# A change to a kernel

A Trainium2 kernel in raw Bass. Each change is traced through the code before it is run; then its result is given, and at the end why.

## The inputs

From the reference program:

~~~python
D_MODEL = 1024
BATCH = 1
SEQ = 512
DEPTH = 2
N_MIXERS = 2
N_A = (DEPTH + 1) // 2
N_B = DEPTH // 2
HG_EXPAND = 128
HG_HEADS = D_MODEL // 128
HG_FDIM = HG_HEADS * HG_EXPAND
HG_VDIM = D_MODEL // HG_HEADS
HG_CHUNK = 64
FOX_HEAD_DIM = 64
FOX_HEADS = D_MODEL // FOX_HEAD_DIM
FOX_BLOCK = 128
D_FF = 4 * D_MODEL
N_MOD = 6
EPS = 1e-6
kernel_name = "hybrid_hgrn2_fox_adaln_block"
_drawn_inputs = setup_inputs
def setup_inputs(seed: int = 0) -> dict:
    key = jax.random.key(seed)
    ks = jax.random.split(key, 20)
    D, F = D_MODEL, HG_FDIM
    nrm = jax.random.normal
    return {
        "x": nrm(ks[0], (BATCH, SEQ, D), jnp.float32),
        "c": nrm(ks[1], (BATCH, D), jnp.float32),
        "w_mod": nrm(ks[2], (DEPTH, D, N_MOD * D), jnp.float32) * (0.5 * D ** -0.5),
        "b_mod": nrm(ks[3], (DEPTH, N_MOD * D), jnp.float32) * 0.02,
        "norm1_w": 1.0 + 0.05 * nrm(ks[4], (DEPTH, D), jnp.float32),
        "norm2_w": 1.0 + 0.05 * nrm(ks[5], (DEPTH, D), jnp.float32),
        "hg_w_in": nrm(ks[6], (N_A, D, 2 * F + 2 * D), jnp.float32) * D ** -0.5,
        "hg_w_out": nrm(ks[7], (N_A, D, D), jnp.float32) * D ** -0.5,
        "hg_lb": 0.5 * nrm(ks[8], (DEPTH + 1, F), jnp.float32),
        "hg_gn_w": 1.0 + 0.05 * nrm(ks[9], (N_A, HG_VDIM), jnp.float32),
        "fox_w_in": nrm(ks[10], (N_B, D, 4 * D + FOX_HEADS), jnp.float32) * D ** -0.5,
        "fox_b_f": jax.random.uniform(ks[11], (N_B, FOX_HEADS), jnp.float32, 1.0, 4.0),
        "fox_qn_w": 1.0 + 0.05 * nrm(ks[12], (N_B, FOX_HEAD_DIM), jnp.float32),
        "fox_kn_w": 1.0 + 0.05 * nrm(ks[13], (N_B, FOX_HEAD_DIM), jnp.float32),
        "fox_w_out": nrm(ks[14], (N_B, D, D), jnp.float32) * D ** -0.5,
        "mlp_w1": nrm(ks[15], (DEPTH, D, D_FF), jnp.float32) * D ** -0.5,
        "mlp_w2": nrm(ks[16], (DEPTH, D_FF, D), jnp.float32) * D_FF ** -0.5,
        "final_w": 1.0 + 0.05 * nrm(ks[17], (D,), jnp.float32),
    }
def setup_inputs(seed=0):
    import zlib
    import numpy as np
    out = dict(_drawn_inputs(seed))
    spreads = {}
    factors = {'norm1_w': 3.949,
     'hg_lb': 8.0,
     'hg_gn_w': 4.854,
     'fox_qn_w': 21.494,
     'fox_kn_w': 8.0,
     'norm2_w': 4.5}
    for name, (base, spread) in spreads.items():
        noise = np.random.default_rng([zlib.crc32(name.encode()), seed]).standard_normal(out[name].shape)
        drawn = base * np.exp(spread * noise) if base else spread * noise
        out[name] = __import__('jax').numpy.asarray(drawn.astype(out[name].dtype))
    for name, factor in factors.items():
        out[name] = (out[name] * factor).astype(out[name].dtype)
    return out
~~~

## The kernel

This version passes the check below. Parts that the changes do not touch are left out, as marked.

~~~python
import numpy as np
import concourse.bass as bass
import concourse.mybir as mybir
from concourse.alu_op_type import AluOpType as ALU
from contextlib import ExitStack
F32 = mybir.dt.float32
F32R = mybir.dt.float32r
BF16 = mybir.dt.bfloat16
U8 = mybir.dt.uint8
ACT = mybir.ActivationFunctionType
AX = mybir.AxisListType
P = 128
T = 512
TT = T // P
D = 1024
KT = D // P
EPS = 1e-6
HEADS = 16
DH = 64
# ... lines 20 to 24 left out
HALF = FF // 2 // P
Q_IN, Q_OUT, Q_MLP = 0, 8, 10
LAYER_QUADS = 26
QUADS = 2 * LAYER_QUADS
C_N1, C_N2, C_FIN, C_LB, C_GN, C_QN, C_KN, C_BF, C_BMOD = 0, 16, 32, 40, 64, 65, 66, 67, 68
C_C = C_BMOD + 96
C_ALL = C_C + 8
# ... lines 32 to 38 stand in the diff
        def sem(name):
            return keep.enter_context(nc.semaphore(name))
        def sb(name, shape, dt, ctx=keep):
            return ctx.enter_context(nc.sbuf_tensor(name, shape, dt))
        x = sb("x", [P, KT, T], F32)
        raw = sb("raw", [P, 4, D], F32)
        whi = sb("whi", [P, 4, D], F32R)
        wlo = sb("wlo", [P, 4, D], F32R)
        par = sb("par", [P, C_ALL], F32)
        mod = sb("mod", [P, 96], F32)
        gain = sb("gain", [P, 4 * KT], F32)
# ... lines 50 to 56 stand in the diff
        causal = sb("causal", [P, P], BF16)
        mhalf = sb("mhalf", [P, 32], F32)
        ssq = sb("ssq", [P, 64], F32)
        rst = sb("rst", [P, 64], F32)
        den = sb("den", [P, 64], F32)
        meand = sb("meand", [P, 2], F32)
        scr = [sb(f"scr{i}", [P, T], F32) for i in range(2)]
        sqb = sb("sqb", [P, T], F32)
        acc = sb("acc", [P, T], F32)
        layer0 = ExitStack()
        mring = sb("mring", [P, 2, D], F32, layer0)
        cb = sb("cb", [P, D], F32, layer0)
# ... lines 69 to 72 left out
        h0 = [sb(n, [P, KT, T], F32R, hg) for n in ("h0hi", "h0lo")]
        head0 = ExitStack()
        modf = sb("modf", [P, 2 * KT, D], F32, head0)
        xn = sb("xn", [P, KT, T], F32, head0)
        head0.close()
        hq, hk, hf = (sb(n, [P, 2 * GH, T], F32, hg) for n in ("hq", "hk", "hf"))
        hv = sb("hv", [P, TT, T], F32, hg)
        hgate = sb("hgate", [P, GH, T], F32, hg)
        adiag = sb("adiag", [P, GH, T], F32, hg)
        y0 = [sb(n, [P, KT, T], F32R, hg) for n in ("y0hi", "y0lo")]
        hg.close()
        mlp0 = ExitStack()
        h1 = [sb(n, [P, KT, T], F32R, mlp0) for n in ("h1hi", "h1lo")]
        a0 = [sb(n, [P, HALF, T], F32R, mlp0) for n in ("a0hi", "a0lo")]
# ... lines 87 to 91 left out
        h2 = [sb(n, [P, KT, T], F32R, fox) for n in ("h2hi", "h2lo")]
        qkt = [sb(n, [P, TT, GW], F32, fox) for n in ("qt", "kt")]
        qk_hi = [sb(n, [P, 2, T], F32R, fox) for n in ("qhi", "khi")]
        qk_lo = [sb(n, [P, 2, T], F32R, fox) for n in ("qlo", "klo")]
        vt = sb("vt", [P, TT, 2 * GW], F32, fox)
        gs = sb("gs", [P, 2, T], F32, fox)
        ot = sb("ot", [P, TT, GW], F32, fox)
        prob = sb("prob", [P, 2, T], F32, fox)
        pT = sb("pT", [P, 2, T], F32, fox)
        fb = sb("fb", [P, 2 * FH, T], F32, fox)
        y1 = [sb(n, [P, KT, T], F32R, fox) for n in ("y1hi", "y1lo")]
        fox.close()
        mlp1 = ExitStack()
        a1 = [sb(n, [P, HALF, T], F32R, mlp1) for n in ("a1hi", "a1lo")]
# ... lines 106 to 112 stand in the diff
        x_in = [sem(f"x_in{i}") for i in range(4)]
        par_in, wf_in = sem("par_in"), sem("wf_in")
        modf_in = [sem(f"modf_in{i}") for i in range(2 * KT)]
        mod_in = [sem(f"mod_in{i}") for i in range(2)]
        mod_used = sem("mod_used")
        mod_set = sem("mod_set")
        consts = sem("consts")
# ... lines 120 to 126 stand in the diff
        ac = sem("ac")
        lb_mx, lb_ex = sem("lb_mx"), sem("lb_ex")
        x_sq, x_upd = sem("x_sq"), sem("x_upd")
# ... lines 130 to 136 stand in the diff
        lvl, sel, qup, kup, kread = (sem(n) for n in ("lvl", "sel", "qup", "kup", "kread"))
        off, o_pe, o_ev = (sem(n) for n in ("off", "o_pe", "o_ev"))
        g_sum, g_var, g_rst, g_bc = (sem(n) for n in ("g_sum", "g_var", "g_rst", "g_bc"))
        hgo = sem("hgo")
        y_t, y_hi, y_lo = (sem(n) for n in ("y_t", "y_hi", "y_lo"))
        ff_r, ff_sq, ff_hi, ff_lo = (sem(n) for n in ("ff_r", "ff_sq", "ff_hi", "ff_lo"))
        f_w, f_wl, f_pe, f_ln, f_out, f_dram = (
# ... lines 144 to 155 left out
        TH = T // 2
        NORM0_BANKS = ps[2:4]
# ... lines 158 to 160 left out
        ADD_AT = {1: 0, 2: 9, 3: 16, 4: 25}
        SUMS_BANK = {1: (0, 6), 2: (2, 3), 3: (0, 6), 4: (2, 3)}
        SPREAD_BANK = {1: (4, 5), 2: (2, 3), 3: (4, 5), 4: (2, 3)}
# ... lines 164 to 175 left out
        def t_buf(th, k):
            i = (KT * th + k) % 4
            return scr[i // 2][:, part(i % 2)]
        UNITS = FH * TT
# ... lines 180 to 209 left out
        V, S, G, PE = nc.vector, nc.scalar, nc.gpsimd, nc.tensor
# ... lines 211 to 214 left out
        def cols(t, i):
            return t[:, P * i:P * (i + 1)]
# ... lines 217 to 223 left out
        def _(sp):
            sp.dma_start(par[:, :], params).then_inc(par_in, 16)
            for i in range(4):
                sp.dma_start(x[:, 2 * i:2 * i + 2, :], x_t[:, 2 * i:2 * i + 2, :]).then_inc(x_in[i], 16)
            def first_rows(m):
                sp.dma_start(modf[:, m, :], mod_rows[m]).then_inc(modf_in[m], 16)
# ... lines 230 to 243 left out
            for j in range(4):
                sp.wait_ge(w_lo, j + 1)
                weight(1, j)
                if j < 2:
                    sp.dma_start(mring[:, j, :], mod_rows[16 + j]).then_inc(mod_in[j], 16)
# ... lines 249 to 272 left out
        def _(act):
            def hi_ahead(quad, j):
                act.wait_ge(pe_blk, quad * 4 + j + 1)
                act.wait_ge(raw_in[j], quad * 16 + 32)
                S.activation(whi[:, j, :], raw[:, j, :], ACT.Copy).then_inc(w_hi, 1)
            def upper(n, th, first, end, h, shift):
                for k in range(first, end):
                    act.wait_ge(h_t, h_at(n, th, k))
                    S.activation(h[0][:, k, part(th)], t_buf(th, k), ACT.Identity,
                                 bias=mod[:, shift + k:shift + k + 1]).then_inc(h_hi, 1)
            def square(n, upd, i, add, t, cols_, dst):
                act.wait_ge(x_upd, upd)
                act.wait_ge(x_acc, add)
                S.activation(dst[:, cols_], x[:, t, cols_], ACT.Square).then_inc(x_sq, 1)
            def square_half(n, th, t):
                r, full_ = (0, 4) if from_w_out(n) else (2, 6)
                upd = UPD_AT[r + 3 * (n > 2)] + full_ + (KT - full_) * th + t - full_ + 1
                add = ADD_AT[n] + full_ - 1 + (KT - full_ - 1) * th + t - full_
                square(n, upd, 0, add, t, part(th), sqb)
            act.wait_ge(par_in, 16)
            S.activation(csil[:, :], par[:, C_C:C_C + KT], ACT.Silu).then_inc(cact, 1)
            act.wait_ge(lb_mx, 1)
            S.activation(lbc[:, 24:48], lbc[:, 0:24], ACT.Exp).then_inc(lb_ex, 1)
            for i in range(4):
                act.wait_ge(x_in[i], 16)
                if i >= 2:
                    act.wait_ge(add0, i - 1)
                S.activation(scr[i % 2][:, :], x[:, 2 * i, :], ACT.Square).then_inc(sq0, 1)
            act.wait_ge(c_bc, 1)
            for i in range(2):
                S.activation(cb[:, T * i:T * i + T], ps[i][:, :], ACT.Copy).then_inc(cb_in, 1)
            def first_hi(j):
                act.wait_ge(raw_in[j], 16)
# ... lines 306 to 312 stand in the diff
                S.activation(scr[k % 2][:, :], xn[:, k, :], ACT.Identity, scale=gain[:, k:k + 1],
                             bias=mod[:, SH1 + k:SH1 + k + 1]).then_inc(h_32, 1)
                act.wait_ge(h_32, k + 1)
                S.activation(h0[0][:, k, :], scr[k % 2][:, :], ACT.Copy).then_inc(h_hi, 1)
            first_hi(0)
            first_hi(1)
# ... lines 319 to 321 left out
            for k in range(1, KT):
                if k >= SCALES:
                    m = KT + k
                    act.wait_ge(scale_mul, k - SCALES + 1)
                    S.activation(modf[:, m, :], modf[:, m, :], ACT.Copy,
                                 accum_out=mod[:, m:m + 1]).then_inc(scale_sum, 1)
                upper_0(k)
            def hg_dense(s, b):
                n = 6 + 8 * s + b
                g, j = s + 1, b % 2
                at = 2 * (g % 2) + j
# ... lines 333 to 335 left out
                if b < 2:
                    S.activation(hgate[:, j, :], ps[6 + j][:, :], ACT.Silu).then_inc(ev_g, 1)
                elif b < 4:
                    if g >= 2:
                        act.wait_ge(y_t, 2 * (g - 2) + 2)
                    S.activation(hq[:, at, :], ps[4 + j][:, :], ACT.Silu).then_inc(ev_q, 1)
                elif b < 6:
                    S.activation(hf[:, at, :], ps[6 + j][:, :], ACT.Sigmoid)
                    S.activation(hk[:, at, :], ps[6 + j][:, :], ACT.Sigmoid, scale=-1.0).then_inc(ev_f, 1)
                elif b == 7:
                    for i in range(2):
                        S.activation(hv[:, 2 * i:2 * i + 2, GW * (g % 2):GW * (g % 2) + GW],
                                     ps[(4 if g else 2) + i][:, :].rearrange("p (t v) -> p t v", v=GW), ACT.Copy).then_inc(ev_v, 1)
                if s >= 0 or b >= 6:
                    hi_ahead(n // 4, n % 4)
            def hg_core(s, slot):
                p0 = 2 * (s % 2)
                if slot == 9:
                    for j in range(GH):
                        act.wait_ge(lvl, 20 * s + 18 + 2)
                        S.activation(hf[:, p0 + j, :], ps[j][:, :], ACT.Copy)
                        S.activation(hk[:, p0 + j, 256:512], ps[2][:, 256 * j:256 * j + 256], ACT.Copy).then_inc(off, 1)
                elif slot == 10:
                    for j in range(GH):
                        act.wait_ge(o_pe, 2 * s + j + 1)
                        S.activation(hk[:, p0 + j, :], ps[3 - j][:, :], ACT.Square)
                        S.activation(hq[:, p0 + j, :], ps[3 - j][:, :], ACT.Copy).then_inc(o_ev, 1)
                elif slot == 12:
                    for j in range(GH):
                        act.wait_ge(y_t, 2 * s + j + 1)
                        S.activation(y0[0][:, 2 * s + j, :], scr[j][:, :], ACT.Copy).then_inc(y_hi, 1)
# ... lines 367 to 414 left out
            def mlp(layer, a, h, shift):
                base = layer * LAYER_QUADS + Q_MLP
                for half in range(2):
                    with act.Fori(0, 4) as q:
                        for j in range(4):
                            act.wait_ge(pe_blk, (q + base + 8 * half) * 4 + j + 1)
# ... lines 421 to 423 left out
                            S.activation(scr[j % 2][:, :], ps[j][:, :], ACT.Relu).then_inc(ff_r, 1)
                            hi_ahead(q + base + 8 * half, j)
                            act.wait_ge(ff_sq, ff_n + 1)
                            S.activation(tile(a[0], q * 4 + j), scr[j % 2][:, :], ACT.Copy).then_inc(ff_hi, 1)
                    if layer == 0 and half:
                        act.wait_ge(wf_in, 16)
                        S.activation(wfs[0][:, :], wf[:, :], ACT.Copy).then_inc(f_w, 1)
# ... lines 431 to 441 left out
            def fox_evict(s, b):
                n = 4 * L + 6 + 8 * s + b
                g = s + 1
                what, j, bank = dense_of(s, b)
                act.wait_ge(pe_blk, n + 1)
                if what == "g":
                    S.activation(gs[:, j, :], ps[bank + j][:, :], ACT.Copy).then_inc(fx_g, 1)
                elif what in "qk" and j:
                    w = "qk".index(what)
                    for i in range(2):
# ... lines 452 to 457 left out
                        S.activation(qkt[w][:, 2 * i:2 * i + 2, :],
                                     ps[bank + i][:, :].rearrange("p (t v) -> p t v", v=GW),
                                     ACT.Copy).then_inc(fx_q, 1)
                elif what == "v" and j:
                    for i in range(2):
                        S.activation(vt[:, 2 * i:2 * i + 2, GW * (g % 2):GW * (g % 2) + GW],
                                     ps[bank + i][:, :].rearrange("p (t v) -> p t v", v=GW), ACT.Copy).then_inc(fx_v, 1)
# ... lines 465 to 467 left out
            def exponents(s, u):
# ... lines 469 to 472 left out
                S.activation(prob[:, u % 2, 0:n], scr[u % 2][:, 0:n], ACT.Exp, scale=-1.0,
                             bias=small[:, c:c + 1], accum_out=den[:, c:c + 1]).then_inc(s_p, 1)
            def gates(s):
                act.wait_ge(fx_g, 2 * s + 2)
                S.activation(gs[:, :, :], gs[:, :, :], ACT.Sigmoid).then_inc(f_gate, 1)
            def turned_out(s, f, w):
                act.wait_ge(f_tr, turns_done(s, f, w))
                S.activation(qk_hi[w][:, f, :], ps[turn_bank(s, f, w)][:, :], ACT.Copy,
                             scale=(qkw[:, 0:1], par[:, C_KN:C_KN + 1])[w]).then_inc(f_te, 1)
            def y_upper(s):
                for f in range(2):
                    act.wait_ge(fy_t, 2 * s + f + 1)
                    S.activation(y1[0][:, 2 * s + f, :], (acc, sqb)[f][:, :], ACT.Copy).then_inc(fy_hi, 1)
# ... lines 486 to 489 left out
            S.activation(gs[:, 0, :], ps[0][:, :], ACT.Abs, bias=par[:, C_BF:C_BF + 1]).then_inc(ac, 1)
            act.wait_ge(ac, 1)
            S.activation(gs[:, 0, :], gs[:, 0, :], ACT.Exp, scale=-1.0).then_inc(ac, 1)
            act.wait_ge(ac, 2)
            S.activation(gs[:, 0, :], gs[:, 0, :], ACT.Ln, bias=1.0).then_inc(f_ln, 1)
# ... lines 495 to 530 left out
        def _(pool):
# ... lines 532 to 569 left out
            def root(ready, ready_at, n, done, at=0):
                pool.wait_ge(ready, ready_at)
                G.tensor_tensor(rst[:, at:at + n], ssq[:, at:at + n], mhalf[:, 0:n], ALU.pow).then_inc(done, 1)
# ... lines 573 to 580 left out
            pool.wait_ge(cb_in, 2)
            for k in range(SCALES, KT):
                pool.wait_ge(modf_in[KT + k], 16)
                G.tensor_tensor(modf[:, KT + k, :], modf[:, KT + k, :], cb[:, :], ALU.mult).then_inc(scale_mul, 1)
            for s in range(GROUPS):
                p0 = 2 * (s % 2)
                for slot in range(len(ENDS[s])):
                    if 1 <= slot < SPLITS - 1:
                        m = 1 << (slot - 1)
                        shape = [P, T // (2 * m), m]
                        for j in range(GH):
# ... lines 592 to 595 left out
                            G.tensor_tensor(kv[:, :, 0, :], kv[:, :, 0, :], tv[:, :, 1, 0:1].broadcast_to(shape),
                                            ALU.mult).then_inc(kup if last else kread, 1)
                            if not last:
                                pool.wait_ge(kread, 14 * s + 2 * (slot - 1) + j + 1)
                                pool.wait_ge(qup, 18 * s + 2 * slot + j + 1)
                                G.tensor_tensor(tv[:, :, 0, 0], tv[:, :, 0, 0], tv[:, :, 1, 0],
                                                ALU.mult).then_inc(kup, 1)
                    if slot == 11:
                        root(g_var, s + 1, 4 * GH, g_rst)
            def half_root(n, th):
                root(n_var, norm_at(n, th), 2, n_rst, 2 * th)
# ... lines 607 to 617 left out
        def _(pe):
# ... lines 619 to 621 left out
            def product(out, w, k, hh, first, last):
                wh, wl = whi[:, w, P * k:P * k + P], wlo[:, w, P * k:P * k + P]
                PE.matmul(out, wh, hh[0], start=first, stop=False)
                PE.matmul(out, wh, hh[1], start=False, stop=False)
                return PE.matmul(out, wl, hh[0], start=False, stop=last)
            def feature_block(quad, j, bank, h, k0=0, first=True, last=True):
                split(quad, j)
                for k in range(KT):
                    mm = product(ps[bank][:, :], j, k, [h[0][:, k0 + k, :], h[1][:, k0 + k, :]],
                                 first and k == 0, last and k == KT - 1)
                mm.then_inc(pe_blk, 1)
# ... lines 633 to 641 left out
            def spread_c():
                pe.wait_ge(cact, 1)
                for k in range(KT):
                    mm = PE.matmul(cols(ps[k // 4], k % 4), csil[:, k:k + 1].broadcast_to([P, P]), ident[:, :],
                                   start=True, stop=True)
                mm.then_inc(c_bc, 1)
            def norm_0():
# ... lines 649 to 660 stand in the diff
                for t in range(TT):
# ... lines 662 to 676 stand in the diff
                pe.wait_ge(x_sq, squares_at(n, th))
                for i in range(2):
                    PE.matmul(bank[:, i:i + 1], cols(acc, 2 * th + i), meand[:, 0:1], start=i == 0, stop=False,
                              skip_group_check=True)
                for i in range(2):
                    mm = PE.matmul(bank[:, i:i + 1], cols(sqb, 2 * th + i), meand[:, 0:1], start=False, stop=True,
                                   skip_group_check=True)
                mm.then_inc(n_sum, 1)
            def spread(n, th):
                bank = ps[SPREAD_BANK[n][th]]
                pe.wait_ge(n_rst, norm_at(n, th))
                if from_w_out(n) and th == 0:
                    pe.wait_ge(x_upd, UPD_AT[3 * (n > 2)] + 9)
                for i in range(2):
                    mm = PE.matmul(cols(bank, i), rst[:, 2 * th + i:2 * th + i + 1].broadcast_to([P, P]), ident[:, :],
                                   start=True, stop=True)
                mm.then_inc(n_bc, 1)
# ... lines 694 to 703 stand in the diff
                for k in range(4 * half, 4 * half + 4):
                    mm = product(ps[bank][:, :], n % 4, k, [h[0][:, k, :], h[1][:, k, :]], k == 0, k == KT - 1)
                    if between is not None and k == 4 * half + 1:
                        between()
                if half:
                    mm.then_inc(pe_blk, 1)
            def quarter_token(n, quarter, bank, h, between=None):
# ... lines 711 to 713 left out
                for k in (2 * quarter, 2 * quarter + 1):
                    w0 = slice(GW * (k % 4), GW * (k % 4) + GW)
                    for t in range(TT):
                        o = ps[bank + t // 2][:, GW * (t % 2):GW * (t % 2) + GW]
                        hh, hl = cols(h[0][:, k, :], t), cols(h[1][:, k, :], t)
                        PE.matmul(o, hh, whi[:, j, w0], start=k == 0 and t % 2 == 0, stop=False, skip_group_check=True)
                        PE.matmul(o, hl, whi[:, j, w0], start=False, stop=False, skip_group_check=True)
                        mm = PE.matmul(o, hh, wlo[:, j, w0], start=False, stop=k == KT - 1, skip_group_check=True)
# ... lines 722 to 725 left out
            def hg_half(s, i):
                b, half = i // 2, i % 2
                n, g, j = 6 + 8 * s + b, s + 1, b % 2
                if half == 0:
                    if b < 2:
                        pe.wait_ge(ev_f, 2 * s + j + 1)
                    elif b < 4 and g:
                        pe.wait_ge(ev_v, 2 * (g - 1) + 2)
                    elif b in (4, 5) and g:
                        pe.wait_ge(ev_g, 2 * s + j + 1)
                    elif b == 6 and g:
                        pe.wait_ge(ev_q, 2 * g + 2)
                if b < 6:
# ... lines 739 to 745 stand in the diff
                    if k == 0:
                        split(0, j)
# ... lines 748 to 755 stand in the diff
                p0 = 2 * (s % 2)
                for j in range(GH):
                    kk, qq = hk[:, p0 + j, :], hq[:, p0 + j, :]
                    if slot < SPLITS:
                        lv = slot
                        if lv == 0:
# ... lines 762 to 772 left out
                        if lv == 0:
                            for t in range(TT):
                                mm = PE.matmul(cols(ps[j], t), cols(kk, t), cols(qq, t), start=True, stop=True)
                        elif lv == MASKED - 1:
                            m = P // 2
                            for t in range(TT):
                                mm = PE.matmul(ps[j][0:m, P * t + m:P * t + P], kk[:, P * t:P * t + m],
                                               qq[:, P * t + m:P * t + P], start=True, stop=True)
                        elif lv < MASKED - 1:
                            m = 1 << (lv - 1)
                            for t in range(TT):
                                mm = PE.matmul(second_halves(cols(ps[j], t), m), cols(kk, t),
                                               second_halves(cols(qq, t), m), start=True, stop=True)
                        elif lv == 8:
                            PE.matmul(cols(ps[j], 0), cols(kk, 0), cols(qq, 1), start=True, stop=True)
                            mm = PE.matmul(cols(ps[j], 3), cols(kk, 2), cols(qq, 3), start=True, stop=True)
                        else:
                            PE.matmul(ps[j][:, 128:384], cols(kk, 0), qq[:, 256:512], start=True, stop=True)
                            mm = PE.matmul(ps[2][:, 256 * j:256 * j + 256], cols(kk, 1), qq[:, 256:512],
                                           start=True, stop=True)
                        mm.then_inc(lvl, 1)
                    elif slot == 10:
                        pe.wait_ge(off, 2 * s + GH)
                        o, at = ps[3 - j], p0 + j
                        v = [hv[:, t, P * at:P * at + P] for t in range(TT)]
                        f_, k_ = hf[:, at, :], hk[:, at, :]
                        parts = [(0, P, v[0], cols(adiag[:, j, :], 0)), (P, T, v[0], f_[:, 0:384]),
                                 (256, T, v[1], k_[:, 256:512]), (384, T, v[2], f_[:, 384:512])]
                        parts += [(P * t, P * t + P, v[t], cols(adiag[:, j, :], t)) for t in range(1, TT)]
                        for i, (a, b, lhs, rhs) in enumerate(parts):
                            mm = PE.matmul(o[:, a:b], lhs, rhs, start=i == 0, stop=i == len(parts) - 1,
                                           skip_group_check=True)
                        mm.then_inc(o_pe, 1)
                    elif slot == 11:
# ... lines 807 to 850 left out
            def mlp(layer, h, a, n):
                base = layer * LAYER_QUADS + Q_MLP
                for half in range(2):
# ... lines 854 to 870 left out
                    with pe.Fori(first, 4) as q:
                        for j in range(4):
                            pe.wait_ge(ff_r, q * 4 + (32 * layer + 16 * half + j - 3))
                            feature_block(q + base + 8 * half, j, j, h)
                    with pe.Fori(0, 4 - half) as q:
                        for j in range(4):
                            if j % 2 == 0:
                                pe.wait_ge(x_upd, q * 2 + (UPD_AT[3 * layer + 1 + half] + j // 2 - 1))
                            if j < 2:
                                pe.wait_ge(ff_lo, 32 * layer + 16 * half + KT * (j + 1))
# ... lines 881 to 896 left out
            def fox_half(s, i, between=None):
                b, half = i // 2, i % 2
                n, g = 4 * L + 6 + 8 * s + b, s + 1
                what, j, bank = dense_of(s, b)
# ... lines 901 to 919 left out
            def turn(s, f, w):
                bank = ps[turn_bank(s, f, w)]
# ... lines 922 to 937 left out
            def scores(s, pair):
# ... lines 939 to 950 left out
                for b in range(2):
                    PE.matmul(ps[3 * b][:, n - P:n], identb[:, :], causal[:, :],
                              start=False, stop=True, skip_group_check=True).then_inc(s_pe, 1)
# ... lines 954 to 1023 left out
            for s in range(GROUPS):
                for u in range(UNITS):
                    if u % 2 and u + 1 < UNITS:
                        scores(s, (u + 1) // 2)
                    elif u % 2 and s + 1 < GROUPS:
# ... lines 1029 to 1033 left out
                    elif s and u == 0:
# ... lines 1035 to 1056 left out
            sums(4, 1)
            spread(4, 1)
        @block.vector
        def _(dve):
            chain = [0]
            def link(ins):
                chain[0] += 1
                ins.then_inc(dv, 1)
                dve.wait_ge(dv, chain[0])
# ... lines 1066 to 1072 stand in the diff
                                ALU.subtract).then_inc(h_lo, 1)
            def variance(n, th):
                dve.wait_ge(n_sum, norm_at(n, th))
                eps_var(ps[SUMS_BANK[n][th]][:, 0:2], 2, 2 * th).then_inc(n_var, 1)
            def normed_tokens(n, th, first, end, h, shift):
                if first == 0:
                    dve.wait_ge(n_bc, norm_at(n, th))
                for k in range(first, end):
                    if KT * th + k >= 4:
                        dve.wait_ge(h_lo, h_at(n, th, k) - 4)
                    V.scalar_tensor_tensor(out=t_buf(th, k), in0=x[:, k, part(th)],
                                           scalar=gain[:, KT * n + k:KT * n + k + 1],
                                           in1=ps[SPREAD_BANK[n][th]][:, 0:TH], op0=ALU.mult, op1=ALU.mult).then_inc(h_t, 1)
                for k in range(first, end):
                    dve.wait_ge(h_hi, h_at(n, th, k))
                    V.scalar_tensor_tensor(out=h[1][:, k, part(th)], in0=t_buf(th, k),
                                           scalar=mod[:, shift + k:shift + k + 1],
                                           in1=h[0][:, k, part(th)].bitcast(F32), op0=ALU.add,
                                           op1=ALU.subtract).then_inc(h_lo, 1)
            def modulation(mq, j):
# ... lines 1093 to 1096 left out
                V.tensor_tensor_reduce(out=mring[:, s, :], in0=mring[:, s, :], in1=cb[:, :], scale=1.0, scalar=0.0,
                                       op0=ALU.mult, op1=ALU.add, accum_out=dots[:, j:j + 1]).then_inc(mod_used, 1)
                if j == 3:
                    dve.wait_ge(mod_used, mq * 4 + 4)
                    V.tensor_copy(mod[:, bass.ds(mq * 4 + 16, 4)], dots[:, :]).then_inc(mod_set, 1)
# ... lines 1102 to 1106 left out
            def add_bias(lo_, hi_):
                link(V.tensor_tensor(mod[:, lo_:hi_], mod[:, lo_:hi_], par[:, C_BMOD + lo_:C_BMOD + hi_], ALU.add))
            def gains(i, norm_col, scale_col):
                link(V.scalar_tensor_tensor(out=gain[:, KT * i:KT * i + KT], in0=mod[:, scale_col:scale_col + KT],
                                            scalar=1.0, in1=par[:, norm_col:norm_col + KT],
                                            op0=ALU.add, op1=ALU.mult))
# ... lines 1113 to 1116 left out
            lb = [par[:, C_LB + KT * i:C_LB + KT * i + KT] for i in range(3)]
            link(V.tensor_tensor(small[:, 0:8], lb[0], lb[1], ALU.max))
            link(V.tensor_tensor(small[:, 8:16], small[:, 0:8], lb[2], ALU.max))
            for i in range(3):
                ins = V.tensor_tensor(lbc[:, KT * i:KT * i + KT], lb[i], small[:, 8:16], ALU.subtract)
            ins.then_inc(lb_mx, 1)
            V.tensor_scalar(qkw[:, :], par[:, C_QN:C_QN + 1], DH ** -0.5, None, ALU.mult)
            dve.wait_ge(lb_ex, 1)
            link(V.tensor_tensor(small[:, 0:8], lbc[:, 32:40], lbc[:, 40:48], ALU.add))
            link(V.tensor_tensor(small[:, 8:16], small[:, 0:8], lbc[:, 24:32], ALU.add))
            link(V.reciprocal(small[:, 16:24], small[:, 8:16]))
            V.tensor_tensor(lbc[:, 0:8], lbc[:, 24:32], small[:, 16:24], ALU.mult)
            link(V.tensor_tensor(lbc[:, 8:16], small[:, 0:8], small[:, 16:24], ALU.mult))
            V.tensor_scalar(small[:, 24:32], par[:, C_BMOD + SC1:C_BMOD + SC1 + KT], 1.0, None, ALU.add)
            for i in range(4):
                dve.wait_ge(x_in[i], 16)
# ... lines 1133 to 1193 stand in the diff
            def hg_dense(s, b):
                n, g, j = 6 + 8 * s + b, s + 1, b % 2
                if b in (4, 5):
                    at = 2 * (g % 2) + j
                    dve.wait_ge(ev_f, 2 * g + j + 1)
                    c = 2 * g + j
                    V.tensor_scalar(hf[:, at, :], hf[:, at, :], lbc[:, 8 + c:9 + c], lbc[:, c:c + 1],
                                    ALU.mult, ALU.add)
                    V.tensor_scalar(hk[:, at, :], hk[:, at, :], lbc[:, 8 + c:9 + c], None, ALU.mult).then_inc(kf, 1)
                if s < 0:
                    lower_ahead(n)
                elif n > 6:
# ... lines 1206 to 1209 left out
            def hg_core(s, slot):
                p0 = 2 * (s % 2)
                lv, m = slot, 1 << max(slot - 1, 0)
                for j in range(GH):
                    q, f = hq[:, p0 + j, :], hf[:, p0 + j, :]
                    if slot < SPLITS - 1:
                        dve.wait_ge(lvl, 20 * s + 2 * lv + j + 1)
                        bank = ps[j][:, :].rearrange("p (t q) -> p t q", q=P)
                        ad = adiag[:, j, :].rearrange("p (t q) -> p t q", q=P)
                        if lv == 0:
                            V.tensor_tensor(q, q, f, ALU.mult).then_inc(qup, 1)
                            V.tensor_tensor(ad, bank, ident[:, :].unsqueeze(1).broadcast_to([P, TT, P]),
                                            ALU.mult).then_inc(sel, 1)
# ... lines 1223 to 1225 left out
                        V.tensor_tensor(qv[:, :, 1, :], qv[:, :, 1, :],
                                        tv[:, :, 0, 0:1].broadcast_to([P, T // (2 * m), m]), ALU.mult).then_inc(qup, 1)
                        if lv < MASKED:
                            nb = P // (2 * m)
                            mask = second_halves(masks[:, lv, :], m).unsqueeze(1).broadcast_to([P, TT, nb, m])
# ... lines 1231 to 1233 left out
                    elif slot == 10:
                        dve.wait_ge(o_ev, 2 * s + j + 1)
                        dve.wait_ge(ev_g, 2 * s + j + 1)
                        V.tensor_tensor(hgate[:, j, :], hgate[:, j, :], q, ALU.mult).then_inc(hgo, 1)
# ... lines 1238 to 1240 left out
                elif slot == 12:
                    for j in range(GH):
# ... lines 1243 to 1246 left out
                        V.scalar_tensor_tensor(out=scr[j][:, :], in0=hgate[:, j, :], scalar=par[:, C_GN:C_GN + 1],
                                               in1=ps[1 + 2 * j][:, :], op0=ALU.mult, op1=ALU.mult).then_inc(y_t, 1)
# ... lines 1249 to 1257 left out
            def update(t, bank, cols_, gate):
                V.scalar_tensor_tensor(out=x[:, t, cols_], in0=ps[bank][:, cols_], scalar=mod[:, gate + t:gate + t + 1],
                                       in1=x[:, t, cols_], op0=ALU.mult, op1=ALU.add).then_inc(x_upd, 1)
            def added(square_at, cols_):
                dve.wait_ge(x_sq, square_at)
                V.tensor_tensor(acc[:, cols_], acc[:, cols_], sqb[:, cols_], ALU.add).then_inc(x_acc, 1)
# ... lines 1264 to 1318 left out
            def finished(th):
                dve.wait_ge(n_bc, norm_at(4, th))
                for k in range(KT):
                    V.scalar_tensor_tensor(out=x[:, k, part(th)], in0=x[:, k, part(th)],
                                           scalar=par[:, C_FIN + k:C_FIN + k + 1],
                                           in1=ps[SPREAD_BANK[4][th]][:, 0:TH], op0=ALU.mult, op1=ALU.mult).then_inc(out_t_ready, 1)
            def first_part(q0, gate, start_at):
                with dve.Fori(0, 4) as q:
                    for j in range(0, 4, 2):
                        n = q * 2 + j // 2
                        dve.wait_ge(pe_blk, (q + q0) * 4 + j + 2)
                        V.scalar_tensor_tensor(out=tile(x, n), in0=ps[4 + j // 2][:, :], scalar=col(mod, n + gate),
                                               in1=tile(x, n), op0=ALU.mult, op1=ALU.add).then_inc(x_upd, 1)
# ... lines 1332 to 1343 left out
            def mlp(layer, a, gate, half0, h, shift):
                base = layer * LAYER_QUADS + Q_MLP
                for half in range(2):
                    with dve.Fori(0, 4) as q:
                        for j in range(4):
                            n = q * 4 + (32 * layer + 16 * half + j)
                            dve.wait_ge(ff_r, n + 1)
                            V.tensor_tensor(scr[j % 2][:, :], scr[j % 2][:, :], scr[j % 2][:, :], ALU.mult).then_inc(ff_sq, 1)
# ... lines 1352 to 1368 left out
            def sums(g, w):
                for i in range(2):
                    dve.wait_ge(fx_q, 4 * g + 2 * w + i + 1)
                    V.tensor_reduce(out=ssq[:, 16 * w + 8 * i:16 * w + 8 * i + 8],
                                    in_=(sqb, acc)[i][:, :].rearrange("p (a d) -> p a d", d=DH), axis=AX.X,
                                    op=ALU.add).then_inc(fss, 1)
                    dve.wait_ge(fss, 4 * g + 2 * w + i + 1)
                    at = slice(16 * w + 8 * i, 16 * w + 8 * i + 8)
                    V.tensor_scalar(ssq[:, at], ssq[:, at], 1.0 / DH, EPS, ALU.mult, ALU.add).then_inc(f_var, 1)
            def normed(g, w):
                for i in range(2):
                    dve.wait_ge(f_rst, 4 * g + 2 * w + i + 1)
                    v = qkt[w][:, 2 * i:2 * i + 2, :].rearrange("p t (a d) -> p (t a) d", d=DH)
                    V.tensor_tensor(v, v, rst[:, 16 * w + 8 * i:16 * w + 8 * i + 8].unsqueeze(2).broadcast_to([P, 8, DH]),
                                    ALU.mult).then_inc(f_nrm, 1)
# ... lines 1384 to 1387 left out
            def biased(c):
# ... lines 1389 to 1395 left out
                V.tensor_tensor_reduce(out=scr[b][:, 0:n], in0=ps[3 * b][:, 0:n],
                                       in1=fb[:, FH * (s % 2) + 2 * f + b, 0:n], scale=-1.0, scalar=3e38,
                                       op0=ALU.add, op1=ALU.min, accum_out=small[:, c:c + 1]).then_inc(s_ns, 1)
# ... lines 1399 to 1410 left out
            def heads_out(s, f):
                c = UNITS * s + 2 * TT * f
                over = rst[:, 32 + 8 * f:40 + 8 * f]
                dve.wait_ge(s_pv, c + 2 * TT)
                V.reciprocal(over, den[:, c:c + 2 * TT]).then_inc(s_rd, 1)
# ... lines 1416 to 1418 left out
                for b in range(2):
                    ins = V.tensor_tensor(ot[:, :, P * f + DH * b:P * f + DH * b + DH],
# ... lines 1421 to 1423 left out
                ins.then_inc(s_o, 1)
            def gated(s):
                for f in range(2):
                    dve.wait_ge(ot_tr, 2 * s + f + 1)
                    dve.wait_ge(f_gate, s + 1)
                    V.tensor_tensor((acc, sqb)[f][:, :], ps[2 - f][:, :], gs[:, f, :], ALU.mult).then_inc(fy_t, 1)
# ... lines 1430 to 1440 left out
            V.tensor_tensor_scan(out=gs[:, 1, :], data0=prob[:, 0, :], data1=scr[1][:, :], initial=0.0,
                                 op0=ALU.mult, op1=ALU.add).then_inc(f_out, 1)
# ... lines 1443 to 1452 left out
            for s in range(GROUPS):
                for u in range(UNITS):
# ... lines 1455 to 1469 left out
                    if s + 1 < GROUPS:
                        for w in range(2):
                            if u == 5 + 4 * w:
                                sums(s + 1, w)
# ... lines 1474 to 1488 left out
_INS = ("x_t", "stream", "mod_rows", "w_forget", "params")
def _laid_out(i):
    def feature_block(w, n):
        return w[:, P * n:P * n + P].reshape(KT, P, P).transpose(1, 0, 2).reshape(P, D)
    def token_blocks(w, c0):
        part = w[:, c0:c0 + GW].reshape(2, 4, P, GW).transpose(0, 2, 1, 3)
        return list(part.reshape(2, P, D))
    hg_in, fox_in = i["hg_w_in"][0], i["fox_w_in"][0]
    blocks = []
    for layer in range(2):
        def gate_blocks(g):
            w = (hg_in, fox_in)[layer]
            return [feature_block(w, 24 + 2 * g + j) for j in range(2)]
        for g in range(GROUPS):
            if g and layer == 0:
                blocks += gate_blocks(g - 1)
            if layer == 0:
                for part in (0, 1):
                    blocks += [feature_block(hg_in, 8 * part + 2 * g + j) for j in range(2)]
# ... lines 1508 to 1516 left out
        blocks += [feature_block(w_out, n) for n in range(KT)]
        w1, w2 = i["mlp_w1"][layer], i["mlp_w2"][layer]
        for half in range(2):
            blocks += [feature_block(w1, HALF * half + n) for n in range(HALF)]
            for n in range(KT):
                for s in range(2):
                    k0 = D * (2 * half + s)
# ... lines 1524 to 1531 stand in the diff
        return v.reshape(-1, P).T
    bias = np.zeros((P, 1), np.float32)
    bias[0:HEADS, 0] = i["fox_b_f"][0]
    twice = [np.concatenate([i[n][0], i[n][0]])[:, None] for n in ("fox_qn_w", "fox_kn_w")]
    params = np.concatenate(
        [columns(i["norm1_w"].reshape(-1)), columns(i["norm2_w"].reshape(-1)), columns(i["final_w"]),
         columns(i["hg_lb"].reshape(-1)), i["hg_gn_w"][0][:, None], *twice, bias,
         columns(i["b_mod"].reshape(-1)), columns(i["c"].reshape(-1))], axis=1)
    x_t = np.ascontiguousarray(i["x"][0].T).reshape(KT, P, T).transpose(1, 0, 2)
    return {"x_t": x_t, "stream": stream, "mod_rows": mod_rows,
            "w_forget": feature_block(gate, 0), "params": params}
def kernel(**inputs):
# ... lines 1544 to 1551 left out
    args.append(nc.dram_tensor("out_t", (P, KT, T), F32, kind="ExternalOutput").ap())
# ... lines 1553 to 1555 left out
    return np.ascontiguousarray(got.transpose(2, 1, 0).reshape(1, T, D))
~~~

## The check

Each version is built for the chip and then run in the instruction-level simulator with its race detector on. The run must end, and the outputs must be finite and agree with the reference within bounds. A version can fail by a data race, a semaphore race, a deadlock, NaN or inf, wrong values, a read of memory that it has not written, or a refusal by the build. The simulator fills memory that was never written with NaN and refuses most reads of bytes that still belong to an earlier tile.

## Change 1, to the kernel above

~~~diff
--- before.py
+++ after.py
@@ -32,7 +32,7 @@
 SH1, SC1, G1, SH2, SC2, G2 = (8 * i for i in range(6))
 MASKED = 8
 SPLITS = 10
-SHIFTS, SCALES = 2, 4
+SCALES = 3
 def build(nc, x_t, stream, mod_rows, w_forget, params, out_t):
     keep = ExitStack()
     with keep:
@@ -50,7 +50,6 @@
         small = sb("small", [P, 64], F32)
         dots = sb("dots", [P, 4], F32)
         csil = sb("csil", [P, KT], F32)
-        part_dot = sb("part_dot", [P, KT], F32)
         qkw = sb("qkw", [P, 1], F32)
         ident = sb("ident", [P, P], F32)
         identb = sb("identb", [P, P], BF16)
@@ -106,7 +105,9 @@
         h3 = [sb(n, [P, KT, T], F32R, mlp1) for n in ("h3hi", "h3lo")]
         mlp1.close()
         fscr = nc.dram_tensor("negf", [HEADS, T], F32).ap()
-        ps = [keep.enter_context(nc.psum_tensor(f"bank{i}", [P, T], F32)) for i in range(8)]
+        c_bank = keep.enter_context(nc.psum_tensor("bank01", [P, 2 * T], F32))
+        ps = [c_bank[:, T * i:T * i + T] for i in range(2)]
+        ps += [keep.enter_context(nc.psum_tensor(f"bank{i}", [P, T], F32)) for i in range(2, 8)]
         raw_in = [sem(f"raw_in{i}") for i in range(4)]
         w_hi, w_lo = sem("w_hi"), sem("w_lo")
         pe_blk = sem("pe_blk")
@@ -120,7 +121,6 @@
         masked = sem("masked")
         cact, c_bc, cb_in = sem("cact"), sem("c_bc"), sem("cb_in")
         sq0, add0, sq0_used = sem("sq0"), sem("add0"), sem("sq0_used")
-        mv, mv_used = sem("mv"), sem("mv_used")
         scale_mul, scale_sum = sem("scale_mul"), sem("scale_sum")
         dv = sem("dv")
         gp = sem("gp")
@@ -130,7 +130,7 @@
         x_acc = sem("x_acc")
         pe_half = sem("pe_half")
         n_sum, n_var, n_rst, n_bc = (sem(n) for n in ("n_sum", "n_var", "n_rst", "n_bc"))
-        h_32 = sem("h_32")
+        h_32, x_n, s_g = sem("h_32"), sem("x_n"), sem("s_g")
         h_t, h_hi, h_lo = (sem(n) for n in ("h_t", "h_hi", "h_lo"))
         ev_q, ev_f, ev_v, ev_g = (sem(n) for n in ("ev_q", "ev_f", "ev_v", "ev_g"))
         kf = sem("kf")
@@ -306,7 +306,9 @@
                 S.activation(whi[:, j, :], raw[:, j, :], ACT.Copy).then_inc(w_hi, 1)
             def upper_0(k):
                 act.wait_ge(h_t, k + 1)
+                act.wait_ge(x_n, k + 1)
                 if k >= 2:
+                    act.wait_ge(s_g, k - 1)
                     act.wait_ge(h_lo, k - 1)
                 else:
                     act.wait_ge(n_sum, 1)
@@ -649,12 +651,9 @@
                 sums = NORM0_BANKS[0]
                 for i in range(4):
                     pe.wait_ge(add0, i + 1)
-                    if i == 3:
-                        pe.wait_ge(sq0, 4)
-                    for a in ((sqb, acc)[i % 2], scr[1])[:2 if i == 3 else 1]:
-                        for t in range(TT):
-                            mm = PE.matmul(sums[:, t:t + 1], cols(a, t), meand[:, 0:1], start=i == 0 and t == 0,
-                                           stop=i == 3, skip_group_check=True)
+                    for t in range(TT):
+                        mm = PE.matmul(sums[:, t:t + 1], cols((sqb, acc)[i % 2], t), meand[:, 0:1],
+                                       start=i == 0 and t == 0, stop=i == 3, skip_group_check=True)
                     mm.then_inc(sq0_used if i < 3 else n_sum, 1)
             def spread_0():
                 pe.wait_ge(n_rst, 1)
@@ -662,15 +661,6 @@
                     mm = PE.matmul(cols(NORM0_BANKS[1], t), rst[:, t:t + 1].broadcast_to([P, P]), ident[:, :],
                                    start=True, stop=True)
                 mm.then_inc(n_bc, 1)
-            def row_dot(n, m):
-                pe.wait_ge(modf_in[m], 16)
-                pe.wait_ge(n_var, 1)
-                if n:
-                    pe.wait_ge((h_t, mv_used)[n % 2], (n + 1) // 2)
-                for k in range(KT):
-                    mm = PE.matmul(NORM0_BANKS[0][:, 16 + m:17 + m], cols(modf[:, m, :], k), csil[:, k:k + 1],
-                                   start=k == 0, stop=k == KT - 1, skip_group_check=True)
-                mm.then_inc(mv, 1)
             def sums(n, th):
                 bank = ps[SUMS_BANK[n][th]]
                 pe.wait_ge(x_acc, adds_at(n, th))
@@ -694,10 +684,7 @@
             pe.wait_ge(consts, 1)
             spread_c()
             norm_0()
-            row_dot(0, SC1)
             spread_0()
-            row_dot(1, SH1)
-            row_dot(2, SC1 + 1)
             def half_feature(n, half, bank, h, between=None):
                 if half == 0:
                     split(n // 4, n % 4)
@@ -739,7 +726,6 @@
                     half_feature(n, half, (6, 4, 6)[b // 2] + j, h0)
                 else:
                     quarter_token(n, i - 12, 4 if g else 2, h0)
-            later_dots = {(0, 1): (3, SH1 + 1), (0, 2): (4, SC1 + 2), (1, 1): (5, SC1 + 3)}
             for k in range(KT):
                 pe.wait_ge(h_lo, k + 1)
                 for j in range(4):
@@ -748,8 +734,6 @@
                     mm = product(ps[4 + j][:, :], j, k, [h0[0][:, k, :], h0[1][:, k, :]], k == 0, k == KT - 1)
                     if k == KT - 1:
                         mm.then_inc(pe_blk, 1)
-                    if (k, j) in later_dots:
-                        row_dot(*later_dots[k, j])
             for i in range(12, 16):
                 hg_half(-1, i)
             def hg_core(s, slot):
@@ -1066,7 +1050,7 @@
             def eps_var(bank_cols, n, at=0):
                 return V.tensor_scalar(ssq[:, at:at + n], bank_cols, EPS, None, ALU.add)
             def normed_0(k):
-                V.tensor_tensor(xn[:, k, :], x[:, k, :], NORM0_BANKS[1][:, :], ALU.mult)
+                return V.tensor_tensor(xn[:, k, :], x[:, k, :], NORM0_BANKS[1][:, :], ALU.mult)
             def lower_0(k):
                 dve.wait_ge(h_hi, k + 1)
                 V.tensor_tensor(h0[1][:, k, :], scr[k % 2][:, :], h0[0][:, k, :].bitcast(F32),
@@ -1133,61 +1117,41 @@
                 if i >= 2:
                     dve.wait_ge(sq0_used, i - 1)
                 b = (sqb, acc)[i % 2][:, :]
-                ins = V.tensor_tensor(b, x[:, 2 * i + 1, :], x[:, 2 * i + 1, :], ALU.mult)
-                if i < 3:
-                    link(ins)
-                    dve.wait_ge(sq0, i + 1)
-                    ins = V.tensor_tensor(b, b, scr[i % 2][:, :], ALU.add)
-                ins.then_inc(add0, 1)
+                link(V.tensor_tensor(b, x[:, 2 * i + 1, :], x[:, 2 * i + 1, :], ALU.mult))
+                dve.wait_ge(sq0, i + 1)
+                V.tensor_tensor(b, b, scr[i % 2][:, :], ALU.add).then_inc(add0, 1)
             def first_gain(k, total):
                 return V.tensor_scalar(gain[:, k:k + 1], total, small[:, 24 + k:25 + k], par[:, C_N1 + k:C_N1 + k + 1],
                                        ALU.add, ALU.mult)
-            def gain_of_row(n, k):
-                dve.wait_ge(mv, n + 1)
-                return first_gain(k, NORM0_BANKS[0][:, 16 + SC1 + k:17 + SC1 + k]).then_inc(mv_used, 1)
-            def shift_of_row(n, k):
-                dve.wait_ge(mv, n + 1)
-                at = C_BMOD + SH1 + k
-                V.tensor_scalar(mod[:, SH1 + k:SH1 + k + 1], NORM0_BANKS[0][:, 16 + SH1 + k:17 + SH1 + k],
-                                par[:, at:at + 1], None, ALU.add).then_inc(h_t, 1)
-            def shift_dot(k):
-                dve.wait_ge(modf_in[SH1 + k], 16)
-                to = (part_dot[:, k:k + 1], mod[:, SH1 + k:SH1 + k + 1])
-                at = C_BMOD + SH1 + k
-                for i in range(2):
-                    half = modf[:, SH1 + k, T * i:T * i + T]
-                    ins = V.tensor_tensor_reduce(out=half, in0=half, in1=ps[i][:, :], scale=1.0,
-                                                 scalar=(par[:, at:at + 1], to[0])[i], op0=ALU.mult, op1=ALU.add,
-                                                 accum_out=to[i])
-                    if i == 0:
-                        link(ins)
-                return ins
+            def row_dot(m):
+                dve.wait_ge(modf_in[m], 16)
+                return V.tensor_tensor_reduce(out=modf[:, m, :], in0=modf[:, m, :], in1=c_bank[:, :], scale=1.0,
+                                              scalar=par[:, C_BMOD + m:C_BMOD + m + 1] if m < KT else 0.0,
+                                              op0=ALU.mult, op1=ALU.add, accum_out=mod[:, m:m + 1])
+            dve.wait_ge(c_bc, 1)
+            link(row_dot(SC1))
+            first_gain(0, mod[:, SC1:SC1 + 1])
             dve.wait_ge(n_sum, 1)
             eps_var(NORM0_BANKS[0][:, 0:TT], TT).then_inc(n_var, 1)
             lower(0, 0)
-            gain_of_row(0, 0)
+            row_dot(SH1).then_inc(h_t, 1)
+            link(row_dot(SC1 + 1))
+            first_gain(1, mod[:, SC1 + 1:SC1 + 2])
             dve.wait_ge(n_bc, 1)
-            normed_0(0)
-            shift_of_row(1, 0)
-            normed_0(1)
-            lower_0(0)
-            gain_of_row(2, 1)
-            shift_of_row(3, 1)
-            normed_0(2)
-            lower_0(1)
-            gain_of_row(4, 2)
-            dve.wait_ge(c_bc, 1)
-            shift_dot(2).then_inc(h_t, 1)
-            normed_0(3)
-            gain_of_row(5, 3)
-            shift_dot(3).then_inc(h_t, 1)
-            lower_0(2)
-            for k in range(4, KT):
-                normed_0(k)
-                shift_dot(k)
-                lower_0(k - 1)
-                dve.wait_ge(scale_sum, k - SCALES + 1)
-                first_gain(k, mod[:, SC1 + k:SC1 + k + 1]).then_inc(h_t, 1)
+            normed_0(0).then_inc(x_n, 1)
+            for k in range(1, KT):
+                normed_0(k).then_inc(x_n, 1)
+                if k == 1:
+                    lower_0(0)
+                row_dot(SH1 + k).then_inc(h_t, 1)
+                if k > 1:
+                    lower_0(k - 1)
+                if k + 1 < SCALES:
+                    link(row_dot(SC1 + k + 1))
+                    first_gain(k + 1, mod[:, SC1 + k + 1:SC1 + k + 2]).then_inc(s_g, 1)
+                elif k + 1 < KT:
+                    dve.wait_ge(scale_sum, k + 2 - SCALES)
+                    first_gain(k + 1, mod[:, SC1 + k + 1:SC1 + k + 2]).then_inc(s_g, 1)
             lower_0(KT - 1)
             dve.wait_ge(masked, 1)
             dve.wait_ge(cb_in, 2)
@@ -1524,8 +1488,6 @@
                     blocks.append(feature_block(w2[k0:k0 + D], n))
     stream = np.stack(blocks)
     mod_rows = np.ascontiguousarray(i["w_mod"].transpose(0, 2, 1)).reshape(2 * 48, P, D)
-    for m in list(range(SHIFTS)) + [KT + k for k in range(SCALES)]:
-        mod_rows[m] = feature_block(i["w_mod"][0], m)
     gate = np.zeros((D, P), np.float32)
     gate[:, 0:HEADS] = fox_in[:, 4 * D:]
     def columns(v):
~~~

### Trace

1. The diff, in order.
   - `SHIFTS` is removed and `SCALES` goes from 4 to 3.
   - `part_dot` is removed.
   - Banks 0 and 1 become one tensor, `c_bank` [128, 1024], and `ps[0]`, `ps[1]` become slices of it.
   - Semaphores `mv`, `mv_used` go; `x_n`, `s_g` come.
   - `upper_0` (ScalarE) waits on `x_n`, and on `s_g` from k=2.
   - `norm_0` drops the separate `scr[1]` matmuls and the `sq0` wait.
   - `row_dot` on PE and its `later_dots` go.
   - `normed_0` returns its instruction.
   - The VectorE prologue is rewritten: the fourth square is added in place and `row_dot(m)` reads all of `c_bank`.
   - The host no longer re-lays out some `mod_rows`.

2. Names and layout. No printed line still uses `SHIFTS`, `mv` or `part_dot`. Lines 230-243, which order the row loads, are left out. `ps[0]` is now a sliced view that gets sliced again, as `kk = hk[:, p0 + j, :]` followed by `cols(kk, t)` already does. Total PSUM is 4 KiB + 6 × 2 KiB = 16 KiB, which is exact. `spread_c` writes `cols(ps[k // 4], k % 4)`, 128 columns inside one bank each, so `c_bank[:, 128k + j]` holds silu(c) of feature 128k+j. Host row m is now [128 outputs, 1024 inputs] for every m, which matches an elementwise product with `c_bank`.

3. Values. For m<8 the reduction starts from `par[:, C_BMOD + m]`, so `mod[:, SH1+k]` includes the bias. For m=8..10 it starts from 0.0, and `first_gain` adds `small[:, 24+k]`, which is bias+1, then multiplies by the norm weight. Rows 11..15 come from Pool and ScalarE without bias, through the same `first_gain`. Each element is covered once.

4. Sum of squares. For i=0..3 VectorE squares x[2i+1], `link`s, waits `sq0` i+1, adds `scr[i % 2]`, and increments `add0`. PE waits `add0` i+1, and `n_sum` rises after i=3. Could `upper_0(1)` overwrite `scr[1]` too soon? It waits `n_sum` 1, which follows `add0` 4, the last reader. Squares into `sqb`/`acc` at i=2,3 wait `sq0_used` 1 and 2. The group starts once with `start=i == 0 and t == 0`, and no `row_dot` group on PE now uses that bank. This holds.

5. Semaphore counts. `h_t`: one from `row_dot(SH1)`, seven from k=1..7, total 8 as before (2+2+4). `x_n`: 1+7=8. `s_g`: k=1 gives gain 2 (value 1), k=2 gives gain 3 (value 2), k=6 gives gain 7 (value 6); `upper_0(2)` wants 1 and `upper_0(7)` wants 6. `scale_sum`: rows 11..15 give 5; VectorE waits 1 at k=2 and 5 at k=6. All agree.

6. Is there a cycle? VectorE at k=1 reaches `lower_0(0)`, needing `h_hi` 1, and so `upper_0(0)` with `h_t` 1, `x_n` 1; both were issued before. At k=2 VectorE issues `row_dot(SH1+2)` (`h_t` 3), then `lower_0(1)`, which needs `upper_0(1)` with `h_t` 2, `x_n` 2. Next it waits `scale_sum` 1, which ScalarE issues at its k=3 after `upper_0(2)`; that wants `h_t` 3, `x_n` 3, `s_g` 1, `h_lo` 1, all supplied. At k=6 the wait for `scale_sum` 5 stands behind `upper_0(6)`, with `s_g` 5 set at k=5 and `h_lo` 5 at k=6. There is no cycle.

7. Same-engine hazards on VectorE. Gains 0, 1 and 2 read a `mod` column straight after `link(row_dot(...))`, so the statistic has landed; the Trainium skill's Vector engine page warns that it would be stale otherwise. Gains 3..7 wait `scale_sum`. Gains 0 and 1 have no increment of their own, but `h_t` 1 and 2 come from later instructions of the strict FIFO.

8. Reuse of `modf` space by `hq`, `hk`, `hf`. PE no longer reads `modf`; the last VectorE read of it precedes `lower_0(7)`. PE waits `h_lo` 8 before finishing the first blocks, and their evictions follow `pe_blk`. Banks 0 and 1 are rewritten by PE only after that same `h_lo` 8, behind the last `row_dot`.

9. New readers of banks 0 and 1 against ScalarE. ScalarE runs `act.wait_ge(c_bc, 1)` and then `S.activation(cb[:, T * i:T * i + T], ps[i][:, :], ACT.Copy)` for i=0,1, incrementing `cb_in`. VectorE now runs `dve.wait_ge(c_bc, 1)` and `link(row_dot(SC1))`, which reads `c_bank[:, :]`, that is, all of banks 0 and 1 on all four quadrants. What orders the two readers? `c_bc` releases both. The VectorE waits before it are `x_in`, `sq0` 4, `sq0_used` and `modf_in[8]`. `sq0` 4 comes from the square immediately before the two copies on ScalarE, so it proves neither copy done. `cb_in` is waited by VectorE only after the whole loop.

10. Was it ordered before? The old `shift_dot(2)` stood after `lower_0(1)`, which waits `h_hi` 2; ScalarE raises that after both copies in program order. So the old `c_bc` wait was backed by `h_hi`, and the change moves the first read ahead of that. The later new reads are safe: `lower(0, 0)` belongs to weight slot 0's split, whose upper half is `first_hi(0)`, issued after the copies; its body is left out, but `h_hi` 1 covers the reads from k=1 on anyway.

11. Does the overlap occur? After the last square, ScalarE takes about (172+512)/1.2 ≈ 570 ns per copy, about 1140 ns for two, if `c_bc` is already up. VectorE after `sq0` 4 does one 512-column add, about 0.6 to 0.7 µs, and then starts `row_dot(SC1)` if row 8 has arrived. That puts its bank 0 and 1 reads beside ScalarE's second copy from bank 1. Even with other timing nothing orders them. Both are reads, so no byte is changed by either; but the Trainium skill's PSUM page states that ScalarE-read with VectorE-read of one bank and quadrant raises a collision and returns wrong data.

12. Weighing. Counts, values, gains and buffer reuse close. The one open place is `link(row_dot(SC1))` against the `cb` copies on banks 0 and 1: an unordered two-engine access to one bank. It is met early, before any output. What remains uncertain is whether the detector counts two reads as a bank conflict. The forecast is a PSUM bank conflict between VectorE and ScalarE in the prologue.

Verdict before the run: it fails with a data race (chance of passing: 36 in 100).

### Result

The version failed with a data race.

~~~text
PsumBankConflict: PSUM bank conflict (core 0): DVE READ(bank01) and the earlier Activation READ(bank01) both use PSUM bank 0, partitions 0-31, and nothing orders them: the earlier instruction is Activation instruction #7 and engine DVE is only synchronized with Activation instructions through #6.
Prior Instruction I-406 : ACT Activation wait:S[c_bc]>=1 out=[dt.float32@cb_set:[[1024, 128], [1, 512]]] in=[dt.float32@bank01_set:[[1024, 128], [1, 512]], 0, 1, 0] func=ActivationFunctionType.Copy  update:S[cb_in]++1
Current Instruction I-9325 : DVE TENSOR_TENSOR_REDUCE wait:S[modf_in8]>=16 out=[dt.float32@modf_set+8192:[[16384, 128], [1, 1024]], dt.float32@mod_set+8:[[96, 128], [1, 1]]] in=[dt.float32@modf_set+8192:[[16384, 128], [1, 1024]], dt.float32@bank01_set:[[1024, 128], [1, 1024]], 0, 1] isa_opcode=174 verify=True op_name=TENSOR_TENSOR_REDUCE rd1_en=True subdim=0 shape=CustomDveShape.TTSS imm2=0.0 row=1 perf_max=0 stateful=False 
~~~

## Trying a fix

Step 9 found this. The DVE reader waiting for `modf_in8` is `link(row_dot(SC1))`; Activation #7, on `cb_in`, is a `cb` copy from bank 0, and DVE knows ScalarE only through #6. The first read needs both copies done, so `cb_in` must reach 2 before it.

~~~diff
--- before.py
+++ after.py
@@ -1130,4 +1130,5 @@
                                               op0=ALU.mult, op1=ALU.add, accum_out=mod[:, m:m + 1])
             dve.wait_ge(c_bc, 1)
+            dve.wait_ge(cb_in, 2)
             link(row_dot(SC1))
             first_gain(0, mod[:, SC1:SC1 + 1])
~~~

With `cb_in` at 2 both ScalarE copies have finished before any `row_dot` reads `c_bank`, and every later `row_dot` follows in VectorE order. No cycle arises: the copies need only `c_bc` and the squares, whose `add0` waits VectorE has already served. No count changes. The remaining risk is a second fault that this one hid, in the left-out row loads or in the reuse of banks 0 and 1 and of `modf`; steps 5, 6 and 8 make that unlikely. Chance of passing: 86 in 100.

The patched version passed the check.

The run confirms that the added `cb_in` wait clears the conflict and that no second fault was hidden behind it; the patched version was not run on a chip. The patch cures the fault with no more order than needed: `row_dot(SC1)` reads both banks, so it needs both copies done. The `c_bc` wait could have been replaced instead, since it is now redundant.

## Why change 1 failed

The Trainium skill's PSUM page gives the rule: a ScalarE read overlapping a VectorE read on one bank and quadrant raises `PSUM_COLLISION` on a chip and mostly returns wrong data (not run here). So the second reader needs the first reader's completion. Before the change, `shift_dot(2)` stood behind `lower_0(1)`, whose `h_hi` wait follows both copies on ScalarE.

The trace in hindsight. The forecast was right. Step 9 decided it, by finding that `c_bc` releases both readers and that `sq0` 4 proves neither copy done. Its list of the VectorE waits before that read is incomplete: it omits `dve.wait_ge(lb_ex, 1)`, but ScalarE raises `lb_ex` before the squares, so that wait proves neither copy done either. Step 10 names correctly the `h_hi` protection in the older order. The result settles step 12's doubt: the detector does count two reads as a bank conflict. Step 10's claim about `lower(0, 0)` and step 2's about the row loads touch left-out lines, and neither carried the verdict. Step 11's timing is an estimate that the verdict did not need; the message names the bank 0 copy, which step 11 did not single out. Step 6 has one false detail: it puts `h_lo` 5 at k=6, but `lower_0(k - 1)` runs `lower_0(4)` at k=5, so `h_lo` reaches 5 at k=5 and 6 at k=6. `upper_0(6)` is supplied all the same, so the finding that there is no cycle stands, and the patched version ran to the end.

To carry over. When a change moves an engine's first read of a PSUM bank earlier, check that the read is still ordered against every access by another engine to that bank in the same quadrants, reads included, and not only after the matmul that filled it. The order may be indirect, through a later event of the other engine, as it was through `h_hi` here.
